# A change to a kernel

A Trainium2 kernel in raw Bass. Each change is traced through the code before it is run; then its result is given, and at the end why.

## The inputs

From the reference program:

~~~python
D_MODEL = 1024
BATCH = 1
SEQ = 512
DEPTH = 2
N_MIXERS = 2
N_LRU = (DEPTH + 1) // 2
N_FOX = DEPTH // 2
D_RNN = D_MODEL
LRU_BLOCKS = 16
LRU_BLOCK_DIM = D_RNN // LRU_BLOCKS
CONV_WIDTH = 4
LRU_C = 8.0
N_HEADS = 16
HEAD_DIM = D_MODEL // N_HEADS
Q_BLOCK = 128
D_FF = 4 * D_MODEL
EPS = 1e-6
NEG_INF = -1e30
N_A = DEPTH // 2
N_B = DEPTH - N_A
HEAD_DIM_2 = 64
N_HEADS_2 = D_MODEL // HEAD_DIM_2
N_META = 16
BLOCK = 128
PAD = BLOCK - N_META
D_DECAY_LORA = max(32, int(round(1.8 * D_MODEL ** 0.5 / 32)) * 32)
D_AAA_LORA = max(32, int(round(1.8 * D_MODEL ** 0.5 / 32)) * 32)
D_MV_LORA = max(32, int(round(1.3 * D_MODEL ** 0.5 / 32)) * 32)
D_GATE_LORA = max(32, int(round(0.6 * D_MODEL ** 0.8 / 32)) * 32)
D_FF_2 = int(math.ceil(8 * D_MODEL / 3 / 256)) * 256
CONV_WIDTH_2 = 3
GN_EPS = 64e-5
RMS_EPS = 1e-6
_drawn_inputs = setup_inputs
def setup_inputs(seed=0):
    out = dict(first_inputs(seed))
    for name, value in second_inputs(seed + 1).items():
        if name != "x":
            out[name + "_2"] = value
    return out
def setup_inputs(seed=0):
    import zlib
    import numpy as np
    out = dict(_drawn_inputs(seed))
    spreads = {}
    factors = {'mix_norm': 3.589,
     'lru_b_r': 4.889,
     'lru_b_i': 3.22,
     'fox_q_gain': 8.0,
     'fox_k_gain': 8.0,
     'norm_mix_g_2': 5.287,
     'norm_ffn_g_2': 5.079,
     'ffn_conv_b_2': 24.083,
     'rw_w1_2': 8.0,
     'rw_w2_2': 8.0,
     'rw_a0_2': 4.724,
     'rw_a1_2': 4.767,
     'rw_a2_2': 4.781,
     'rw_lnx_g_2': 64.0,
     'rw_lnx_b_2': 64.0,
     'kv_norm_g_2': 29.882,
     'final_norm_g_2': 8.089,
     'rw_kk_2': 2.825}
    for name, (base, spread) in spreads.items():
        noise = np.random.default_rng([zlib.crc32(name.encode()), seed]).standard_normal(out[name].shape)
        drawn = base * np.exp(spread * noise) if base else spread * noise
        out[name] = __import__('jax').numpy.asarray(drawn.astype(out[name].dtype))
    for name, factor in factors.items():
        out[name] = (out[name] * factor).astype(out[name].dtype)
    return out
~~~

## The kernel

This version passes the check below. Parts that the changes do not touch are left out, as marked.

~~~python
from contextlib import ExitStack
import concourse.bass as bass
from concourse import mybir
F32 = mybir.dt.float32
ALU = mybir.AluOpType
ACT = mybir.ActivationFunctionType
AX = mybir.AxisListType.X
P = 128
D = 1024
KT = D // P
SEQ = 512
META = 16
TOK = SEQ + META
HEADS = 16
HD = 64
# ... lines 16 to 26 left out
GW = 256
NB = 4
# ... lines 29 to 31 left out
        self.base = {}
    def add(self, name, readers):
        self.base[name] = len(self.readers)
        self.readers += readers
# ... lines 36 to 40 left out
        self.base = {}
    def add(self, name, units):
        self.base[name] = len(self.units)
        self.units += units
# ... lines 45 to 50 left out
def plan_product(k, name, src, cols, readers, kc=None):
    rows = src.shape[0]
# ... lines 53 to 61 left out
    norm, k.norm_due = k.norm_due, None
# ... lines 63 to 69 left out
    for n, (c, w) in enumerate(groups):
        if norm and n == 1:
            done += 1
        for k0 in range(0, nk, kc):
            nkk = min(kc, nk - k0)
            copies = []
            full = min(rows - k0 * P, nkk * P) // P
# ... lines 77 to 92 left out
    norm, head = k.norm_in[name]
    return k.psum.base[name] + f + (1 if norm and f >= head else 0)
def product(pe, k, name, rhs, ready, after=None, width=None):
    rows, nk, kc, groups = k.products[name]
# ... lines 97 to 99 left out
    for c, w in groups:
        nt = tiles(w)
        for k0 in range(0, nk, kc):
# ... lines 103 to 105 left out
            for j in range(nt):
# ... lines 107 to 110 left out
                for kk in range(nkk):
                    kt = k0 + kk
# ... lines 113 to 135 left out
def filled(eng, k, g):
    eng.wait_ge(k.full, g + 1)
def was_read(eng, k, g):
    if isinstance(g, tuple):
        eng.wait_ge(*g)
        return
    eng.wait_ge(k.read[k.psum.readers[g]], k.psum.read_out(g))
def freed(k, g, ins):
    ins.then_inc(k.read[k.psum.readers[g]], 1)
ONE, TWO, SEVEN, SIX, FOUR, FIVE, THREE = range(7)
class Steps:
    def __init__(self, sem, base):
        self.sem, self.base = sem, base
    def wait(self, eng, n):
        eng.wait_ge(self.sem, self.base + n)
def weight_steps(k, groups):
    k.n_weight_sums += 4 * groups
    return Steps(k.weight_summed, k.n_weight_sums - 4 * groups)
def input_steps(k, n):
    k.n_input_sums += n
    return Steps(k.input_summed, k.n_input_sums - n)
def plan_seven(k, name, src, pairs, row0=0, nk=None, s1_apart=True):
    nk = nk or tiles(src.shape[0])
    norm, k.norm_due = k.norm_due, None
    one = ["act"] + ["dve"] * 6
    k.psum.add(name, one[:2])
    if norm:
        k.psum.add(norm, ["act"])
    k.psum.readers += one[2:] + one * (len(pairs) - 1)
    whole = nk <= KT
    k.sevens[name] = (pairs, nk, whole, norm)
    rows = src[row0 * P:(row0 + nk) * P, :]
    units = []
    for n, (c1, c2) in enumerate(pairs):
        def until(i):
            return ("full", seventh(k, name, n, i) + 1)
        if whole:
            for c, i in ((c1, SIX), (c2, FOUR)):
                units.append(([(0, P, 0, nk, GW, rows[:, c:c + GW].rearrange("(t p) n -> p t n", p=P))], until(i)))
        else:
            for c, odd, i in ((c1, 0, SIX if s1_apart else FIVE), (c1, 1, SIX), (c2, 0, SEVEN), (c2, 1, FOUR)):
                half = rows[:, c:c + GW].rearrange("(t q p) n -> q p t n", q=2, p=P)[odd]
                units.append(([(0, P, 0, nk // 2, GW, half)], until(i)))
    k.weights.add(name, units)
    return norm
def seventh(k, name, n, i):
    return k.psum.base[name] + 7 * n + i + (1 if k.sevens[name][3] and (n or i >= SEVEN) else 0)
def weight_blocks(k, name, n):
    pairs, nk, whole, norm = k.sevens[name]
# ... lines 185 to 193 left out
def product_seven(pe, k, name, X, S, T, hw, ready, summed):
    pairs, nk, whole, norm = k.sevens[name]
    half = nk // 2
    for n in range(len(pairs)):
        a11, a12, a21, a22 = weight_blocks(k, name, n)
        s1, s2, s4 = S
# ... lines 200 to 235 left out
def weight_sums(dve, k, name, n, S, summed, part):
    a11, a12, a21, a22 = weight_blocks(k, name, n)
    s1, s2, s4 = S
    N = 4 * n
    if part in (0, "a21"):
        for b in range(4):
            block_landed(dve, k, name, n, b)
        dve.tensor_tensor(a21, a11, a21, ALU.subtract).then_inc(summed.sem, 1)
    if part in (0, "s2"):
        if n:
            filled(dve, k, seventh(k, name, n - 1, SIX))
        summed.wait(dve, N + 1)
        dve.tensor_tensor(s2, a22, a21, ALU.subtract).then_inc(summed.sem, 1)
    if part == 1:
        if n:
            filled(dve, k, seventh(k, name, n - 1, THREE))
        summed.wait(dve, N + 2)
        dve.tensor_tensor(s4, a12, s2, ALU.subtract).then_inc(summed.sem, 1)
        if s1 is None:
            filled(dve, k, seventh(k, name, n, ONE))
        dve.tensor_tensor(a11 if s1 is None else s1, s2, a11, ALU.add).then_inc(summed.sem, 1)
def in_place(X, T, a, b, hw):
    return T[3][:, a:b, :] if len(T) > 3 else X[:, 2 * a:2 * b:2, hw:2 * hw]
def input_sums(dve, X, T, a, b, hw, parts, done, which=(0, 1, 2, 3)):
    b11, b12 = X[:, 2 * a:2 * b:2, 0:hw], X[:, 2 * a:2 * b:2, hw:2 * hw]
    b21, b22 = X[:, 2 * a + 1:2 * b:2, 0:hw], X[:, 2 * a + 1:2 * b:2, hw:2 * hw]
    t1, t2, t4 = (t[:, a:b, :] for t in T[:3])
    t3 = in_place(X, T, a, b, hw)
    for i in which:
        if i:
            parts.wait(dve, done + min(i, 2))
        o, x, y, op = ((t3, b22, b12, ALU.subtract), (t2, t3, b11, ALU.add), (t4, t2, b21, ALU.subtract),
                       (t1, b22, t2, ALU.subtract))[i]
        dve.tensor_tensor(o, x, y, op).then_inc(parts.sem, 1)
NEEDS = {SEVEN: 1, SIX: 2, FOUR: 3, FIVE: 4}
def keep_first(act, k, name, n, t, hw):
    g = seventh(k, name, n, ONE)
    filled(act, k, g)
    if n:
        was_read(act, k, seventh(k, name, n - 1, THREE))
    freed(k, g, act.copy(t, k.pp[g % NB][:, :, 0:hw]))
def combine(dve, k, name, n, t, u, hw, add, before=None, middle=None, late=None):
    before = before or (lambda e, q, w: None)
    def bank(i):
        g = seventh(k, name, n, i)
        filled(dve, k, g)
        return g, k.pp[g % NB][:, :, 0:hw]
    was_read(dve, k, seventh(k, name, n, ONE))
    before(dve, (0, 0), t)
    g, y = bank(TWO)
    add(dve, (0, 0), t, y, ALU.add, g)
    g, y = bank(SEVEN)
    freed(k, g, dve.tensor_tensor(u, t, y, ALU.add))
    was_read(dve, k, g)
    g, y = bank(SIX)
    link(dve, k, dve.tensor_tensor(u, u, y, ALU.add))
    freed(k, g, dve.tensor_tensor(t, t, y, ALU.add))
    was_read(dve, k, g)
    before(dve, (1, 0), u)
    before(dve, (1, 1), u)
    g, y = bank(FOUR)
    add(dve, (1, 0), u, y, ALU.subtract, g)
    g, y = bank(FIVE)
    add(dve, (1, 1), u, y, ALU.add, None)
    freed(k, g, dve.tensor_tensor(t, t, y, ALU.add))
    was_read(dve, k, g)
    if middle:
        middle(dve)
    if late:
        late(dve)
    before(dve, (0, 1), t)
    g, y = bank(THREE)
    add(dve, (0, 1), t, y, ALU.add, g)
def halves(ap):
    return ap.rearrange("p (h n) -> p h n", h=2)
# ... lines 311 to 315 left out
    k.psum, k.weights, k.products, k.n_used = Psum(), Weights(), {}, 0
# ... lines 317 to 319 left out
        def sem(name):
            return ctx.enter_context(nc.semaphore(name))
        k.sem = sem
        k.pp = [ctx.enter_context(nc.psum_tensor(f"pp{i}", [P, 2, 512], F32)) for i in range(NB)]
# ... lines 324 to 331 left out
        k.small = sb("small", [P, 64])
        k.sq = sb("sq", [P, 3, TOK])
        k.rs = sb("rs", [P, TOK])
# ... lines 335 to 338 left out
        k.arena = sb("arena", [P, k.NA])
# ... lines 340 to 344 left out
        def work(at, *shape):
            n = 1
            for s in shape:
                n *= s
            assert at + n <= k.NW, (at, n, k.NW)
            v = k.arena[:, k.w0 + at:k.w0 + at + n]
            if len(shape) == 2:
                v = v.rearrange("p (a b) -> p a b", a=shape[0])
            if len(shape) == 3:
                v = v.rearrange("p (a b c) -> p a b c", a=shape[0], b=shape[1])
            return v
        k.work = work
        k.w_landed = [sem(f"w_landed{i}") for i in range(RING)]
        k.used = sem("w_used")
        k.full = sem("psum_full")
# ... lines 360 to 369 left out
        k.h_ready = sem("h_ready")
        k.step = sem("dve_step")
# ... lines 372 to 411 left out
def link(dve, k, ins):
    k.n_step += 1
    ins.then_inc(k.step, 1)
    dve.wait_ge(k.step, k.n_step)
def param_rows(A):
    rows = []
# ... lines 418 to 444 left out
    at, k.col, copies = 0, {}, []
# ... lines 446 to 462 left out
def pcol(k, name, t=0):
    return k.par[:, k.col[name] + t:k.col[name] + t + 1]
# ... lines 465 to 498 left out
        for p0, p1, t0, t1, w, src in copies:
# ... lines 500 to 540 left out
        def keep(at, op, base, pattern, row, fill=0.0):
# ... lines 542 to 603 left out
    n, hw = k.norms[name]
# ... lines 605 to 623 left out
def keep_roots(dve, k, name, spans, tail=False):
    g = k.psum.base[name]
    filled(dve, k, g)
    for t, (a, b) in enumerate(spans):
        if b - a < P or t == len(spans) - 1:
            break
    full = [t for t, (a, b) in enumerate(spans) if b - a == P]
    op = dve.tensor_copy(k.small[:, 50:50 + len(full)], k.pp[g % NB][:, 0, 0:P * len(full):P])
    for t, (a, b) in enumerate(spans):
        if b - a < P:
            link(dve, k, op)
            op = dve.tensor_copy(k.small[0:b - a, 50 + t:51 + t], k.pp[g % NB][0:b - a, t // 4, t % 4 * P:t % 4 * P + 1])
    if tail:
        link(dve, k, op)
        op = dve.tensor_copy(k.small[:, 50 + len(spans):51 + len(spans)], k.pp[g % NB][:, 1, 0:1])
    freed(k, g, op)
def root(act, k, name):
    g, hw = k.psum.base[name], k.norms[name][1]
    filled(act, k, g)
    freed(k, g, act.activation(halves(k.rs[:, 0:2 * hw]), k.pp[g % NB][:, :, 0:hw], ACT.Sqrt, bias=k.small[:, 40:41],
                               scale=1.0 / D))
def stage_scale(k, gains, t0, outs=None, square=False, late=False, last=False):
# ... lines 646 to 650 left out
    hw = W // 2
    k.norms[name] = (n, hw)
    k.norm_due = name
# ... lines 654 to 657 left out
    def scale(e, f):
# ... lines 659 to 693 left out
def h_tile(k, t0, src=None):
    src = src if src is not None else k.h[:, :, 1:TOK + 1]
    hw = (TOK - t0) // 2
    return lambda kt, h: src[:, kt, t0 + h * hw:t0 + (h + 1) * hw]
def h_wait(pe, k, base):
    return lambda kt: pe.wait_ge(k.h_ready, base + kt + 1)
def residual(k, name, t0, scaled=False):
    g = k.psum.base[name]
    hw = (TOK - t0) // 2
# ... lines 703 to 717 left out
def sum_pairs(k, base, X, T, hw, parts):
    def pair(e, f):
        if f % 2:
            e.wait_ge(k.h_ready, base + f + 1)
# ... lines 722 to 732 left out
def residual_adds(k, name, n, t0, hw, product=None, last=True):
    def quarter(q):
# ... lines 735 to 744 left out
    def add(e, q, w, y, op, g):
        x = quarter(q)
        ins = e.tensor_tensor(x, x, y, op)
        if g is None:
            ins.then_inc(k.x_written, 1)
        else:
            freed(k, g, ins)
        then(e, q)
    def add_scaled(e, q, w, y, op, g):
        x = quarter(q)
        ins = e.tensor_tensor(product, w, y, op)
# ... lines 756 to 761 left out
        ins = e.tensor_tensor(x, x, product, ALU.add)
        if last and q[1]:
            ins.then_inc(k.x_written, 1)
# ... lines 765 to 768 left out
def by_token(k, q, hw):
    return k.rs[:, q[1] * hw:(q[1] + 1) * hw].rearrange("p (o n) -> p o n", o=1).to_broadcast([P, 2, hw])
def stage_lru(k):
    t0, hw = META, SEQ // 2
    w_in, w_out = k.A["lru_w_in"][0], k.A["lru_w_out"][0]
    hb = k.h_base
# ... lines 775 to 779 left out
    KH = KT // 2
    T_ = [k.ring[:, 0:KH, KT + i, 0:hw] for i in range(3)]
    S_ = [k.work(i * KH * GW, KH, GW) for i in range(3)]
# ... lines 783 to 786 left out
    xb, xc, r, i, T, gate = k.xb, k.xc, k.lr, k.li, k.lT, k.lgate
# ... lines 788 to 794 left out
    def pe(e):
        product(e, k, "lru_x", h_tile(k, t0), h_wait(e, k, hb))
        turn_other_rows(e, k)
        e.wait_ge(k.wri_loaded, 64)
        for f in range(KT):
            e.wait_ge(conv, f + 1)
            for j in range(2):
# ... lines 802 to 806 left out
                mm.then_inc(k.full, 1)
        product(e, k, "lru_gate", h_tile(k, t0), lambda kt: None)
        def ready_out(i, kk):
            if i in (ONE, TWO):
                e.wait_ge(y_s, 2 * kk + i + 1)
            elif i in NEEDS:
                oin_s.wait(e, 4 * kk + NEEDS[i])
        product_seven(e, k, "lru_out", gate, S_, T_, hw, ready_out, osum_s)
    def act(e):
# ... lines 816 to 818 left out
        e.activation(le, la, ACT.Exp, scale=-1.0).then_inc(lam_s, 1)
        e.wait_ge(lam_s, 2)
        e.activation(la, le, ACT.Ln, bias=1.0).then_inc(lam_s, 1)
# ... lines 822 to 832 left out
        for f in range(KT):
            e.activation(T[:, f, :], r[:, f, :], ACT.Tanh, scale=nc8[:, f:f + 1]).then_inc(ta, 1)
            e.wait_ge(ix_s, f + 1)
            e.activation(xc[:, f, :], r[:, f, :], ACT.Exp, scale=c16[:, f:f + 1]).then_inc(ta, 1)
            e.wait_ge(ta, 3 * f + 2)
            e.activation(r[:, f, :], r[:, f, :], ACT.Exp, scale=c8[:, f:f + 1]).then_inc(ta, 1)
        for f in range(KT):
            e.wait_ge(m2_s, f + 1)
            e.activation(T[:, f, :], T[:, f, :], ACT.Sqrt).then_inc(ms_s, 1)
# ... lines 842 to 847 left out
    def dve(e):
# ... lines 849 to 880 left out
        for f in range(KT):
            e.wait_ge(ta, 3 * f + 3)
            e.scalar_tensor_tensor(T[:, f, :], xc[:, f, :], 1.0, T[:, f, :], ALU.add, ALU.mult).then_inc(m2_s, 1)
# ... lines 884 to 893 left out
        for part in range(2):
            weight_sums(e, k, "lru_out", 0, S_, osum_s, part)
        gated(KT - 1)
        for n in range(2):
            before, add = residual_adds(k, "lru_out", n, t0, hw)
            combine(e, k, "lru_out", n, to, uo, hw, add, before,
                    middle=(lambda e: weight_sums(e, k, "lru_out", 1, S_, osum_s, 0)) if n == 0 else None,
                    late=(lambda e: weight_sums(e, k, "lru_out", 1, S_, osum_s, 1)) if n == 0 else None)
# ... lines 902 to 909 left out
def stage_mlp(k, l):
    t0, hw = META, SEQ // 2
    hb = k.h_base
    NF = FF // P
    up, downs = f"mlp_up{l}", (f"mlp_down{l}a", f"mlp_down{l}b")
    norm = plan_seven(k, up, k.A["mlp_w1"][l], [(2 * n * GW + GW, 2 * n * GW) for n in range(FF // (2 * GW))])
    for i in range(2):
        plan_seven(k, downs[i], k.A["mlp_w2"][l], [(2 * n * GW + GW, 2 * n * GW) for n in range(2)], i * NF // 2, NF // 2)
    NU, KU, KD = FF // (2 * GW), KT // 2, NF // 4
    hid = k.work(0, NF, SEQ)
    at = NF * SEQ
# ... lines 921 to 925 left out
    t, u, product = (k.ring[:, i, KT:KT + 2, 0:hw] for i in range(3))
    X = k.h[:, :, 1 + t0:1 + TOK]
# ... lines 928 to 932 left out
    k.first_sums[norm] = lambda e: [weight_sums(e, k, up, 0, Su, up_s, i) for i in range(2)]
    def pe(e):
        def ready(i, kk):
            if i in (ONE, TWO):
                e.wait_ge(k.h_ready, hb + 2 * kk + i + 1)
            elif i in NEEDS:
                tu_s.wait(e, 4 * kk + NEEDS[i])
        def ready_a(i, kk):
            if i in (ONE, TWO):
                e.wait_ge(squared, kk + 1)
            elif i in NEEDS:
                td_s.wait(e, 4 * kk + NEEDS[i])
        def ready_b(i, kk):
            if i in (ONE, TWO):
                e.wait_ge(squared, NF // 4 + kk + 1)
            elif i in NEEDS:
                td_s.wait(e, 4 * KD + NEEDS[i])
# ... lines 950 to 968 left out
    def dve(e):
        def up_add(n):
            def add(e, q, w, y, op, g):
                f = pair_tile(q, n)
                ins = e.tensor_tensor(hid[:, f:f + 2, q[1] * hw:(q[1] + 1) * hw], w, y, op)
                if g is None:
                    ins.then_inc(made, 1)
                else:
                    freed(k, g, ins)
            return add
        for n in range(NU):
            combine(e, k, up, n, t, u, hw, up_add(n),
                    middle=(lambda e: weight_sums(e, k, up, n + 1, Su, up_s, 0)) if n + 1 < NU else None)
# ... lines 982 to 987 left out
        for part in range(2):
# ... lines 989 to 992 left out
        for name, sums in zip(downs, (down_s, down_sb)):
            for n in range(2):
                before, add = residual_adds(k, name, n, t0, hw, product, last=name == downs[1])
                turn = name == downs[0] and n == 1
                combine(e, k, name, n, t, u, hw, add, before, middle=(lambda e: inputs((0, 1, 2))) if turn else None)
                if n == 0:
                    for part in range(2):
                        weight_sums(e, k, name, 1, Sd, sums, part)
                elif turn:
                    inputs((3,))
                    for part in range(2):
                        weight_sums(e, k, downs[1], 0, Sd, down_sb, part)
# ... lines 1005 to 1010 left out
def plan_tokens(k, name, src, cols, spans, readers):
# ... lines 1012 to 1015 left out
    for c in groups:
        done += n
        units.append(([(0, P, 0, KT, GW, src[:, c:c + GW].rearrange("(t p) n -> p t n", p=P))], ("full", done)))
    k.weights.add(name, units)
    k.products[name] = (groups, spans, n)
def product_tokens(pe, k, name, stationary, ready):
    groups, spans, n = k.products[name]
    g, u = k.psum.base[name], k.weights.base[name]
    for c in groups:
        pe.wait_ge(k.w_landed[u % RING], k.weights.landed(u))
        for j, (a, b) in enumerate(spans):
            if j % 2 == 0:
                take(pe, k, g)
            for kt in range(KT):
                ready(kt)
                mm = pe.matmul(k.pp[g % NB][0:b - a, j % 2, 0:GW], stationary(kt, a, b), k.ring[:, u % RING, kt, 0:GW],
                               start=kt == 0, stop=kt == KT - 1)
            if j % 2 or j == len(spans) - 1:
                mm.then_inc(k.full, 1)
                g += 1
        u += 1
def read_tokens(k, name, eng, me, v, scales):
    groups, spans, n = k.products[name]
    g = k.psum.base[name]
    for c in range(len(groups)):
        for j in range(0, len(spans), 2):
            if k.psum.readers[g] == me:
                filled(eng, k, g)
                for h, (a, b) in enumerate(spans[j:j + 2]):
                    m = b - a
                    o, i, by = v[0:m, j + h, c * GW:(c + 1) * GW], k.pp[g % NB][0:m, h, 0:GW], scales[0:m, j + h:j + h + 1]
                    if me == "act":
                        op = eng.activation(o, i, ACT.Copy, scale=by)
                    else:
                        op = eng.tensor_scalar(o, i, by, None, ALU.mult)
                freed(k, g, op)
            g += 1
def stage_fox(k):
    t0, hw = META, SEQ // 2
# ... lines 1055 to 1070 stand in the diff
    KH = KT // 2
    NC = 10 * P
    at = 0
    q = k.work(at, KT, 2, SEQ); at += KT * 2 * SEQ
# ... lines 1075 to 1082 stand in the diff
    nm, tot, rt = k.rs[:, 0:64], k.rs[:, 64:128], k.rs[:, 128:192]
    rsq = k.sq
    zero, f_s, c_s, c_put, raw_s, qk_s = (k.sem("fox_" + n) for n in (
        "q_zeroed", "f_logit", "decay_ready", "decay_put", "raw_ready", "qk_ready"))
    s_full, p_s, t_full, o_full, e_s, pt_s, max_s, o_s = (k.sem("att_" + n) for n in (
        "scores", "p_ready", "turned", "o_full", "exp_done", "pt_ready", "max_ready", "o_read"))
    blocks = ((3, 0, 0, 0), (2, 1, 0, 512), (0, 1, 3 * P, 896), (1, 2, 0, 1024))
    turns = ((3, ((0, 0), (0, 1), (0, 2), (0, 3)), 0, 512),
             (4, ((1, 1), (1, 2), (1, 3), (3, 3)), 512, 1024),
             (5, ((2, 2), (2, 3)), 1024, 1280))
    put = {0: 0, 1: 512, 3: 896, 2: 1024}
    at_p = {i: c0 for i, bank, b0, c0 in blocks}
    start_early = k.psum.base["fox_out"] % NB < 2
# ... lines 1096 to 1120 stand in the diff
        e.wait_ge(qk_s, 3 * KT)
        e.wait_ge(c_put, 32)
        def scores(n):
            for j, (i, bank, b0, c0) in enumerate(blocks):
                K_ = (i + 1) * P
                if n:
                    e.wait_ge(e_s, 4 * (n - 1) + (1, 3, 3, 4)[j])
                b = k.bank[bank][:, b0:b0 + K_]
                e.matmul(b, q[:, n // 2, n % 2, i * P:K_], kT[:, n // 2, n % 2, 0:K_], start=b0 == 0, stop=False,
# ... lines 1130 to 1142 left out
        def values(f):
# ... lines 1144 to 1146 left out
            for kb in range(4):
                for p in range(2):
                    h = 2 * f + p
                    mm = e.matmul(k.bank[6 + f % 2][p * HD:(p + 1) * HD, kb * P:SEQ], v[:, kb, h * HD:(h + 1) * HD],
                                  pT[:, h % 3, put[kb]:put[kb] + SEQ - kb * P], start=kb == 0, stop=kb == 3,
# ... lines 1152 to 1160 left out
        def ready_out(i, kk):
            if i in (ONE, TWO):
                e.wait_ge(o_s, 2 * kk + i + 1 if start_early else KT)
            elif i in NEEDS:
                oin_s.wait(e, NEEDS[i])
        product_seven(e, k, "fox_out", o, So, T, hw, ready_out, osum_s)
    def act(e):
        was_read(e, k, k.psum.base["fox_f"])
        e.activation(az[0:HEADS, :], zf[0:HEADS, :], ACT.Abs, bias=k.small[0:HEADS, 48:49]).then_inc(f_s, 1)
        e.activation(zf[0:HEADS, :], zf[0:HEADS, :], ACT.Identity, bias=k.small[0:HEADS, 48:49]).then_inc(f_s, 1)
        e.wait_ge(f_s, 2)
# ... lines 1172 to 1205 stand in the diff
                K_ = (i + 1) * P
                e.wait_ge(max_s, 3 * n + bank + 1)
                if n >= 3:
                    e.wait_ge(t_full, 3 * (n - 2))
                e.activation(pr[:, n % 3, c0:c0 + K_], k.bank[bank][:, b0:b0 + K_], ACT.Exp,
                             bias=nm[:, 4 * n + j:4 * n + j + 1], accum_out=tot[:, 4 * n + j:4 * n + j + 1]).then_inc(e_s, 1)
        def copies(n):
            for j, (bank, pairs, c0, c1) in enumerate(turns):
# ... lines 1214 to 1217 left out
        e.wait_ge(qk_s, 3 * KT)
        for n in range(HEADS + 2):
            if n < HEADS:
                exps(n)
            if 0 <= n - 2 < HEADS:
                copies(n - 2)
        e.wait_ge(o_s, KT)
        for n in range(2):
            keep_first(e, k, "fox_out", n, to, hw)
    def dve(e):
# ... lines 1228 to 1269 stand in the diff
                e.wait_ge(s_full, 3 * n + bank + 1)
                op = e.tensor_reduce(nm[:, 4 * n + j:4 * n + j + 1], k.bank[bank][:, b0:b0 + (i + 1) * P], AX, ALU.max,
                                     negate=True)
                if j != 1:
                    op.then_inc(max_s, 1)
        def scale(n):
            e.wait_ge(e_s, 4 * n + 4)
            link(e, k, e.reciprocal(rt[:, 4 * n:4 * n + 4], tot[:, 4 * n:4 * n + 4]))
# ... lines 1278 to 1284 left out
        for n in range(HEADS + 5):
            if n < HEADS:
                maxima(n)
            if 0 <= n - 1 < HEADS:
                scale(n - 1)
# ... lines 1290 to 1292 left out
        weight_sums(e, k, "fox_out", 0, So, osum_s, "a21")
        input_sums(e, o, T, 0, KH, hw, oin_s, 0, (0, 1))
        weight_sums(e, k, "fox_out", 0, So, osum_s, "s2")
        weight_sums(e, k, "fox_out", 0, So, osum_s, 1)
        input_sums(e, o, T, 0, KH, hw, oin_s, 0, (2, 3))
        for n in range(2):
            before, add = residual_adds(k, "fox_out", n, t0, hw)
            combine(e, k, "fox_out", n, to, uo, hw, add, before,
                    middle=(lambda e: weight_sums(e, k, "fox_out", 1, So, osum_s, 0)) if n == 0 else None,
                    late=(lambda e: weight_sums(e, k, "fox_out", 1, So, osum_s, 1)) if n == 0 else None)
    def pool(e):
        for g in x_before:
            was_read(e, k, g)
        e.memset(q, 0.0).then_inc(zero, 1)
        e.memset(kT, 0.0).then_inc(zero, 1)
        for p in range(2):
            r = (1 - p) * HD
            e.wait_ge(zero, 2 + p)
            e.memset(q[r:r + 1, :, p, :], 1.0).then_inc(zero, 1)
        e.wait_ge(t_full, 3 * HEADS)
        e.memset(k.h[:, :, 0:1], 0.0).then_inc(zero, 1)
        e.wait_ge(zero, 5)
# ... lines 1315 to 1318 left out
def stage_rwkv_project(k):
    hw = TOK // 2
    A = k.A
    NG = D // GW
    n_norm = k.n_norm
    k.n_norm += 1
    norm = f"norm{n_norm}"
# ... lines 1326 to 1329 left out
    plan_product(k, "rw_k0", A["rw_wk_2"][0], [(0, 2 * GW)], "act")
# ... lines 1331 to 1365 left out
    (rooted, h_s, xx_s, mix_s, kk_s, sqk_s, root_s, kn_s, cum_s, ex_s, m_s, rk_s, fin_s, bb_s, rest_s) = (
        k.sem("rw_" + n) for n in (
            "rooted", "normed", "shift_ready", "mix_ready", "kk_ready", "kk_square", "kk_root", "kk_normed",
            "cum_ready", "exp_ready", "factor_ready", "rk_ready", "inputs_ready", "b_ready", "rest_ready"))
# ... lines 1370 to 1391 left out
    def pe(e):
        def ready(i):
            return lambda kt: e.wait_ge(mix_s, KT * i + kt + 1)
        def pair_sum(g, t):
# ... lines 1396 to 1398 left out
            mm.then_inc(k.full, 1)
        def first_half():
# ... lines 1401 to 1405 left out
            for kt in range(KT):
                e.wait_ge(mix_s, kt + 1)
                for f in range(4):
# ... lines 1409 to 1411 left out
                    if kt == KT - 1:
                        mm.then_inc(k.full, 1)
# ... lines 1414 to 1426 left out
        for kt in range(KT):
            e.wait_ge(mix_s, 3 * KT + 2 * kt + 2)
# ... lines 1429 to 1434 left out
        mm.then_inc(k.full, 1)
        was_read(e, k, g)
        for u in range(NG):
            w = k.weights.base["rw_up"] + u
            e.wait_ge(k.w_landed[w % RING], k.weights.landed(w))
            for j in range(2):
                for i in range(2):
                    take(e, k, up_tile(i, 2 * u + j))
                for half in range(2):
                    for i in range(2):
# ... lines 1445 to 1447 left out
                        if half:
                            mm.then_inc(k.full, 1)
# ... lines 1450 to 1454 left out
    def act(e):
        e.preload_act_table_set("natural_log_exp_and_others")
        for f in range(KT):
# ... lines 1458 to 1460 left out
            e.activation(k.sq[:, f % 2 if f else 2, :], k.x[:, f, :], ACT.Square).then_inc(k.sq_ready, 1)
# ... lines 1462 to 1465 left out
        e.activation(k.rs[:, :], k.rs[:, :], ACT.Exp, scale=-0.5).then_inc(rooted, 1)
# ... lines 1467 to 1471 left out
        for u in range(NG):
            for f in (2 * u, 2 * u + 1):
# ... lines 1474 to 1476 left out
                e.activation(k.sq[:, f % 3, :], kn[:, f, :], ACT.Square).then_inc(sqk_s, 1)
            for f in (2 * u, 2 * u + 1):
                read(v_tile(f), v[:, f, :])
            for f in (2 * u, 2 * u + 1):
                t = spare[f % 4]
                was_read(e, k, sum_tile(f))
                e.activation(t, t, ACT.Ln).then_inc(root_s, 1)
                e.wait_ge(root_s, 2 * f + 1)
                e.activation(t, t, ACT.Exp, scale=-0.5).then_inc(root_s, 1)
# ... lines 1486 to 1501 left out
        for f in range(KT):
# ... lines 1503 to 1507 left out
            e.activation(spare[j], cums[j], ACT.Exp, scale=-DECAY).then_inc(ex_s, 1)
            e.activation(spare[2 + j], cums[j], ACT.Exp, scale=DECAY).then_inc(ex_s, 1)
            was_read(e, k, up_tile(1, f))
            e.activation(ms[j], a[:, f, :], ACT.Identity, scale=pcol(k, "rw_ka", f), bias=rest[:, f:f + 1]).then_inc(m_s, 1)
            read(r_tile(f), r[:, f, :])
    def dve(e):
# ... lines 1514 to 1516 left out
        def normed(f):
            was_read(e, k, src[f])
            e.scalar_tensor_tensor(h[:, f, :], k.x[:, f, :], pcol(k, "norm_mix0", f), k.rs[:, :], ALU.mult, ALU.mult).then_inc(h_s, 1)
        last = [B["rw_k1"] + 4, B[f"rw_v{NG - 1}"] + 2, B["rw_g1"] + 2]
        def mix(i, f):
# ... lines 1522 to 1525 left out
            if 12 <= n < 3 * KT + 12:
                e.wait_ge(k.full, last[(n - 12) // KT])
# ... lines 1528 to 1537 left out
        def unit(f):
            e.wait_ge(root_s, 2 * f + 2)
# ... lines 1540 to 1548 left out
        def scaled(f):
            was_read(e, k, k_tile(f))
            e.tensor_scalar(kn[:, f, :], kk_[:, f, :], pcol(k, "rw_kk", f), None, ALU.mult).then_inc(kk_s, 1)
# ... lines 1552 to 1608 left out
    def pool(e):
        for f in range(1, KT - 1):
# ... lines 1611 to 1613 left out
            e.tensor_tensor(k.sq[:, 2, :], k.sq[:, 2, :], k.sq[:, f % 2, :], ALU.add).then_inc(k.sq_added, 1)
# ... lines 1615 to 1629 left out
    at = 0
# ... lines 1631 to 1657 left out
    def cols(i, f, c, before=0, n=CH):
# ... lines 1659 to 1671 left out
    def narrow(bank, at=0):
# ... lines 1673 to 2032 left out
def stage_rwkv_out(k):
    hw = TOK // 2
    y, yb, mg = k.rw_s, k.rw_y, k.rw_mg
    NG = D // GW
# ... lines 2037 to 2050 left out
    sq_s, root_s, y_s = (k.sem("gn_" + n) for n in ("square", "root", "gated"))
    KH = KT // 2
    o_s, t_s = weight_steps(k, 2), input_steps(k, 4 * KH)
    T = [k.work(i * KH * hw, KH, hw) for i in range(3)]
    t, u_ = (k.work(3 * KH * hw + i * 2 * hw, 2, hw) for i in range(2))
    rs = k.work(KT * TOK, 4, TOK)
    sq = k.work(KT * TOK + 4 * TOK, 4, TOK)
    S = [k.work(2 * KT * TOK + i * KH * GW, KH, GW) for i in range(3)]
# ... lines 2059 to 2082 left out
    def act(e):
# ... lines 2084 to 2092 left out
        for u in range(NG):
            for f in (2 * u, 2 * u + 1):
# ... lines 2095 to 2098 left out
                freed(k, g, e.activation(halves(rs[:, f % 4, :]), k.pp[g % NB][:, :, 0:hw], ACT.Ln, bias=k.small[:, 41:42],
                                         scale=1.0 / HD))
# ... lines 2101 to 2111 left out
    def dve(e):
# ... lines 2113 to 2135 left out
        for n in range(2):
# ... lines 2137 to 2140 left out
            combine(e, k, "rw_o", n, t, u_, hw, add, before,
                    middle=(lambda e: weight_sums(e, k, "rw_o", 1, S, o_s, 0)) if n == 0 else None,
                    late=(lambda e: weight_sums(e, k, "rw_o", 1, S, o_s, 1)) if n == 0 else None)
    plan_pairs(k, "rw_o", False)
    return Stage(pe, act, dve)
def stage_ffn(k, l):
    hw = TOK // 2
    hb = k.h_base
    NF = FF2 // P
    NU = FF2 // GW
    up, down = f"ffn_up{l}", f"ffn_down{l}"
    norm = plan_seven(k, up, k.A["ffn_up_2"][l], [(FF2 + n * GW, n * GW) for n in range(NU)])
# ... lines 2153 to 2155 left out
    at = 0
# ... lines 2157 to 2168 left out
    X = k.h[:, :, 1:TOK + 1]
# ... lines 2170 to 2175 left out
    k.first_sums[norm] = lambda e: [weight_sums(e, k, up, 0, Su, up_s, i) for i in range(2)]
# ... lines 2177 to 2216 left out
    def dve(e):
        e.wait_ge(pad, 1)
        def store(n):
            def add(e, q, w, y, op, g):
                i = slot(n, q[0], 0)
                o = ub[:, i:i + 2, 2 + q[1] * hw:2 + (q[1] + 1) * hw]
                ins = e.tensor_tensor(o, w, y, op)
                if g is None:
                    link(e, k, ins)
                else:
                    freed(k, g, ins)
                    was_read(e, k, g)
                ins = e.tensor_tensor(o, o, by_token(k, q, hw), ALU.mult)
                if q[1]:
                    ins.then_inc(second if q[0] else first, 1)
# ... lines 2232 to 2240 left out
        for n in range(NU):
            combine(e, k, up, n, t, u, hw, store(n),
                    middle=(lambda e: weight_sums(e, k, up, n + 1, Su, up_s, 0)) if n + 1 < NU else None)
# ... lines 2244 to 2290 left out
    for kt in range(KT):
# ... lines 2292 to 2299 left out
def stage_stick(k):
    hw = TOK // 2
    hb = k.h_base
    A = k.A
    spans = [(t * P, min((t + 1) * P, TOK)) for t in range(5)]
    PAIRS = [(2 * n * GW + GW, 2 * n * GW) for n in range(2)]
    norm = plan_seven(k, "sb_q", A["sb_wq_2"][0], PAIRS)
# ... lines 2307 to 2313 left out
    KH = KT // 2
    KP = 5 * P
    NL, NH = 416, 928
    at = KT * TOK
    q = k.work(at, KT, TOK); at += KT * 2 * TOK
    kT = k.work(at, KT, KP); at += KT * KP
    v = k.work(at, 5, D); at += 5 * D
    o = k.work(at, KT, TOK); at += KT * TOK
    at_v = at - KT * TOK - 5 * D
    S = [k.work(at_v + i * KH * GW, KH, GW) for i in range(3)]
    T = [k.work(at - KT * TOK + i * KH * hw, KH, hw) for i in range(4)]
# ... lines 2325 to 2328 left out
    X = k.h[:, :, 1:TOK + 1]
# ... lines 2330 to 2347 left out
    def first_sums(e):
        weight_sums(e, k, "sb_q", 0, S, q_sums, "a21")
        e.wait_ge(k.h_ready, hb + KT)
        input_sums(e, X, T[:3], 0, KH, hw, q_in, 0, (0, 1))
        weight_sums(e, k, "sb_q", 0, S, q_sums, "s2")
        weight_sums(e, k, "sb_q", 0, S, q_sums, 1)
        input_sums(e, X, T[:3], 0, KH, hw, q_in, 0, (2, 3))
    k.first_sums[norm] = first_sums
# ... lines 2356 to 2359 left out
    before = list(k.x_before)
# ... lines 2361 to 2367 left out
    def pe(e):
        def ready(base, sem, parts):
            def f(i, kk):
                if i in (ONE, TWO):
                    if sem is not None:
                        e.wait_ge(sem, base + 2 * kk + i + 1)
                else:
                    if i in NEEDS:
                        parts.wait(e, NEEDS[i])
# ... lines 2377 to 2389 left out
        def score(u, i):
            n, parts = u // 2, HIGH if u % 2 else LOW
            c, b, t0, t1 = parts[i]
# ... lines 2393 to 2535 left out
    def dve(e):
        def q_add(n):
            def add(e, quarter, w, y, op, g):
                f, cols = pair_tile(quarter, n), slice(quarter[1] * hw, (quarter[1] + 1) * hw)
                ins = e.tensor_tensor(product_, w, y, op)
                if g is None:
                    link(e, k, ins)
                else:
                    freed(k, g, ins)
                    was_read(e, k, g)
                link(e, k, e.scalar_tensor_tensor(q[:, f:f + 2, cols], product_, HD ** -0.5, by_token(k, quarter, hw),
                                                  ALU.mult, ALU.mult))
            return add
        def k_add(n):
            def add(e, quarter, w, y, op, g):
                f = pair_tile(quarter, n)
                out = kT[:, f:f + 2, quarter[1] * hw:(quarter[1] + 1) * hw]
                ins = e.tensor_tensor(out, w, y, op)
                if g is None:
                    link(e, k, ins)
                else:
                    freed(k, g, ins)
                    was_read(e, k, g)
                e.tensor_tensor(out, out, by_token(k, quarter, hw), ALU.mult)
# ... lines 2560 to 2563 left out
        combine(e, k, "sb_q", 0, ta, ua, hw, q_add(0), middle=lambda e: weight_sums(e, k, "sb_q", 1, S, q_sums, 0),
                late=lambda e: weight_sums(e, k, "sb_q", 1, S, q_sums, 1))
        combine(e, k, "sb_q", 1, ta, ua, hw, q_add(1), middle=lambda e: k_inputs((0, 1, 2)))
        for part in range(2):
# ... lines 2568 to 2657 left out
    norm, k.norm_due = k.norm_due, None
# ... lines 2659 to 2664 left out
    hb = k.h_base
# ... lines 2666 to 2728 left out
    k.norm_due, k.norm_in, k.norms, k.norm_order, k.after_tile = None, {}, {}, {}, {}
    k.sevens, k.first_sums, k.n_x, k.n_weight_sums, k.n_input_sums = {}, {}, 0, 0, 0
    k.hold = {}
    plan_params(k)
    at = 0
# ... lines 2734 to 2790 left out
~~~

## The check

Each version is built for the chip and then run in the instruction-level simulator with its race detector on. The run must end, and the outputs must be finite and agree with the reference within bounds. A version can fail by a data race, a semaphore race, a deadlock, NaN or inf, wrong values, a read of memory that it has not written, or a refusal by the build. The simulator fills memory that was never written with NaN and refuses most reads of bytes that still belong to an earlier tile.

## Change 1, to the kernel above

~~~diff
--- before.py
+++ after.py
@@ -1055,16 +1055,17 @@
     w_in, w_out = k.A["fox_w_in"][0], k.A["fox_w_out"][0]
     hb = k.h_base
     spans = [(META + t * P, META + (t + 1) * P) for t in range(4)]
-    NG = 2 * D // GW
+    NQ = D // GW
+    norm = k.norm_due
     plan_product(k, "fox_f", w_in, [(3 * D, 3 * D + HEADS)], "dve")
-    for u in range(NG):
-        plan_product(k, f"fox_qk{u}", w_in, [(u * GW, (u + 1) * GW)], "dve")
-        if u:
-            k.psum.add(f"fox_sum{u - 1}", ["act"] * 2)
+    for n in range(NQ):
+        plan_seven(k, f"fox_qk{n}", w_in, [(2 * n * GW + GW, 2 * n * GW)])
+        if n:
+            k.psum.add(f"fox_sum{n - 1}", ["act"] * 4)
     k.psum.add("fox_roots", ["dve"])
     rspans = [(t * P, (t + 1) * P) for t in range(4)]
     plan_tokens(k, "fox_va", w_in, (2 * D, 2 * D + D // 2), spans, ["act", "dve"])
-    k.psum.add(f"fox_sum{NG - 1}", ["act"] * 2)
+    k.psum.add(f"fox_sum{NQ - 1}", ["act"] * 4)
     plan_tokens(k, "fox_vb", w_in, (2 * D + D // 2, 3 * D), spans, ["act", "dve"])
     last_tile = len(k.psum.readers)
     plan_seven(k, "fox_out", w_out, [(2 * n * GW + GW, 2 * n * GW) for n in range(2)])
@@ -1075,8 +1076,9 @@
     kT = k.work(at, KT, 2, SEQ); at += KT * 2 * SEQ
     v = k.work(at, 4, D); at += 4 * D
     o = k.work(at, KT, SEQ); at += KT * SEQ
-    raw = k.work(at, 4, SEQ)
-    sq = k.work(at + 4 * SEQ, 4, SEQ)
+    raw = k.work(at, 8, SEQ)
+    sq = o[:, 4:8, :]
+    tq, uq = (k.sq[:, 2, 0:SEQ].rearrange("p (j n) -> p j n", j=2), o[:, 3, :].rearrange("p (j n) -> p j n", j=2))
     pT = k.work(at, 3, NC)
     pr = k.arena[:, k.h0:k.h0 + 3 * NC].rearrange("p (s n) -> p s n", s=3)
     zf, az, c = o[:, 0, :], o[:, 1, :], o[:, 2, :]
@@ -1096,25 +1098,42 @@
     T = [k.ring[:, 0:KH, KT + i, 0:hw] for i in range(3)]
     So = [k.work(i * KH * GW, KH, GW) for i in range(3)]
     to, uo = (k.work(3 * KH * GW + i * 2 * hw, 2, hw) for i in range(2))
+    at_v = 2 * KT * 2 * SEQ
+    Sq = [k.work(at_v + i * KH * GW, KH, GW) for i in range(3)]
+    Tq = T + [k.work(at_v + 3 * KH * GW, KH, hw)]
+    X = k.h[:, :, 1 + t0:1 + TOK]
+    qsum_s, qin_s = [weight_steps(k, 1) for n in range(NQ)], input_steps(k, 4)
     osum_s, oin_s = weight_steps(k, 2), input_steps(k, 4)
+    scaled_s, root_s = k.sem("fox_raw_scaled"), k.sem("fox_head_root")
+    def first_sums(e):
+        weight_sums(e, k, "fox_qk0", 0, Sq, qsum_s[0], "a21")
+        e.wait_ge(k.h_ready, hb + KT)
+        input_sums(e, X, Tq, 0, KH, hw, qin_s, 0, (0, 1))
+        weight_sums(e, k, "fox_qk0", 0, Sq, qsum_s[0], "s2")
+        weight_sums(e, k, "fox_qk0", 0, Sq, qsum_s[0], 1)
+        input_sums(e, X, Tq, 0, KH, hw, qin_s, 0, (2, 3))
+    k.first_sums[norm] = first_sums
     def pe(e):
         product(e, k, "fox_f", h_tile(k, t0), h_wait(e, k, hb))
-        def sums(u):
-            for j in range(2):
-                t, g = 2 * u + j, k.psum.base[f"fox_sum{u}"] + j
+        def sums(n):
+            for j in range(4):
+                t, g = 4 * n + j, k.psum.base[f"fox_sum{n}"] + j
                 take(e, k, g)
                 e.wait_ge(raw_s, t + 1)
                 for h in range(2):
                     mm = e.matmul(k.pp[g % NB][:, h, 0:hw], k.pair[:, :], sq[:, t % 4, h * hw:(h + 1) * hw],
                                   start=True, stop=True)
                 mm.then_inc(k.full, 1)
-        for u in range(NG):
-            product(e, k, f"fox_qk{u}", h_tile(k, t0), lambda kt: None)
-            if u:
-                sums(u - 1)
+        def ready_qk(i, kk):
+            if i in NEEDS:
+                qin_s.wait(e, NEEDS[i])
+        for n in range(NQ):
+            product_seven(e, k, f"fox_qk{n}", X, Sq, Tq, hw, ready_qk, qsum_s[n])
+            if n:
+                sums(n - 1)
         turn_roots(e, k, "fox_roots", rspans)
         product_tokens(e, k, "fox_va", lambda kt, a, b: k.h[:, kt, 1 + a:1 + b], lambda kt: None)
-        sums(NG - 1)
+        sums(NQ - 1)
         product_tokens(e, k, "fox_vb", lambda kt, a, b: k.h[:, kt, 1 + a:1 + b], lambda kt: None)
         for g in range(last_tile - NB, last_tile):
             was_read(e, k, g)
@@ -1172,34 +1191,38 @@
         e.activation(az[0:HEADS, :], az[0:HEADS, :], ACT.Exp, scale=-1.0).then_inc(f_s, 1)
         e.wait_ge(f_s, 3)
         e.activation(az[0:HEADS, :], az[0:HEADS, :], ACT.Ln, bias=1.0).then_inc(f_s, 1)
-        def roots(u):
-            for j in range(2):
-                t, g = 2 * u + j, k.psum.base[f"fox_sum{u}"] + j
+        def roots(n):
+            for j in range(4):
+                t, g = 4 * n + j, k.psum.base[f"fox_sum{n}"] + j
                 filled(e, k, g)
-                if t >= 3:
-                    need(e, t - 3)
-                freed(k, g, e.activation(halves(rsq[:, t % 3, 0:SEQ]), k.pp[g % NB][:, :, 0:hw], ACT.Sqrt,
+                if t >= 2:
+                    need(e, t - 2)
+                freed(k, g, e.activation(halves(rsq[:, t % 2, 0:SEQ]), k.pp[g % NB][:, :, 0:hw], ACT.Ln,
                                          bias=k.small[:, 40:41], scale=1.0 / HD))
+                was_read(e, k, g)
+                e.activation(rsq[:, t % 2, 0:SEQ], rsq[:, t % 2, 0:SEQ], ACT.Exp, scale=-0.5).then_inc(root_s, 1)
         def need(e, t):
             e.wait_ge(qk_s, t + 1 if t < KT else KT + 2 * (t - KT + 1))
-        for u in range(NG):
-            for j in range(2):
-                t, g = 2 * u + j, k.psum.base[f"fox_qk{u}"] + j
-                was_read(e, k, g)
-                if t >= 4:
-                    gs = k.psum.base[f"fox_sum{(t - 4) // 2}"] + t % 2
-                    e.wait_ge(k.full, gs + 1)
-                e.activation(sq[:, t % 4, :], raw[:, t % 4, :], ACT.Square).then_inc(raw_s, 1)
-            if u == 2:
+        for n in range(NQ):
+            if n:
+                was_read(e, k, seventh(k, f"fox_qk{n - 1}", 0, THREE))
+            keep_first(e, k, f"fox_qk{n}", 0, tq, hw)
+            if n == 2:
                 e.wait_ge(c_s, 1)
                 e.wait_ge(zero, 4)
                 for p in range(2):
                     e.dma_start(kT[(1 - p) * HD:(1 - p) * HD + 1, :, p, :], c[p:HEADS:2, :]).then_inc(c_put, 16)
-            if u:
-                roots(u - 1)
+            if n:
+                roots(n - 1)
+            for j in range(4):
+                t = 4 * n + j
+                e.wait_ge(scaled_s, 2 * n + j // 2 + 1)
+                if n:
+                    filled(e, k, k.psum.base[f"fox_sum{n - 1}"] + j)
+                e.activation(sq[:, t % 4, :], raw[:, t % 8, :], ACT.Square).then_inc(raw_s, 1)
         was_read(e, k, k.psum.base["fox_roots"])
         read_tokens(k, "fox_va", e, "act", v, k.small[:, 50:55])
-        roots(NG - 1)
+        roots(NQ - 1)
         read_tokens(k, "fox_vb", e, "act", v[:, :, D // 2:D], k.small[:, 50:55])
         def exps(n):
             for j, (i, bank, b0, c0) in enumerate(blocks):
@@ -1228,42 +1251,57 @@
         g = k.psum.base["fox_f"]
         filled(e, k, g)
         freed(k, g, e.tensor_tensor(halves(zf[0:HEADS, :]), k.pp[g % NB][0:HEADS, :, 0:hw], halves(k.rs[0:HEADS, 0:SEQ]), ALU.mult))
-        e.wait_ge(f_s, 4)
-        link(e, k, e.tensor_scalar(zf[0:HEADS, :], zf[0:HEADS, :], -1.0, 0.0, ALU.mult, ALU.max))
-        link(e, k, e.tensor_tensor(zf[0:HEADS, :], zf[0:HEADS, :], az[0:HEADS, :], ALU.add))
-        link(e, k, e.memset(az[0:HEADS, :], 1.0))
-        e.tensor_tensor_scan(c[0:HEADS, :], az[0:HEADS, :], zf[0:HEADS, :], 0.0, ALU.mult, ALU.add).then_inc(c_s, 1)
-        e.wait_ge(zero, 4)
-        link(e, k, e.tensor_scalar(k.small[:, 42:43], pcol(k, "fox_q_gain"), HD ** -0.5, None, ALU.mult))
-        def take_raw(u):
-            for j in range(2):
-                t, g = 2 * u + j, k.psum.base[f"fox_qk{u}"] + j
-                filled(e, k, g)
-                freed(k, g, e.tensor_tensor(halves(raw[:, t % 4, :]), k.pp[g % NB][:, :, 0:hw], halves(k.rs[:, 0:SEQ]), ALU.mult))
-                was_read(e, k, g)
-        take_raw(0)
-        for u in range(NG):
-            if u + 1 < NG:
-                take_raw(u + 1)
-            if u == NG - 1:
-                keep_roots(e, k, "fox_roots", rspans)
-                was_read(e, k, k.psum.base["fox_roots"])
-                read_tokens(k, "fox_va", e, "dve", v, k.small[:, 50:55])
-            for j in range(2):
-                t, g = 2 * u + j, k.psum.base[f"fox_sum{u}"] + j
-                was_read(e, k, g)
-                link(e, k, e.reciprocal(rsq[:, t % 3, 0:SEQ], rsq[:, t % 3, 0:SEQ]))
+        def decay():
+            e.wait_ge(f_s, 4)
+            link(e, k, e.tensor_scalar(zf[0:HEADS, :], zf[0:HEADS, :], -1.0, 0.0, ALU.mult, ALU.max))
+            link(e, k, e.tensor_tensor(zf[0:HEADS, :], zf[0:HEADS, :], az[0:HEADS, :], ALU.add))
+            link(e, k, e.memset(az[0:HEADS, :], 1.0))
+            e.tensor_tensor_scan(c[0:HEADS, :], az[0:HEADS, :], zf[0:HEADS, :], 0.0, ALU.mult, ALU.add).then_inc(c_s, 1)
+            e.wait_ge(zero, 4)
+            link(e, k, e.tensor_scalar(k.small[:, 42:43], pcol(k, "fox_q_gain"), HD ** -0.5, None, ALU.mult))
+        def raw_add(n):
+            def add(e, quarter, w, y, op, g):
+                f = (4 * n + (0 if quarter[0] else 2)) % 8
+                out = raw[:, f:f + 2, quarter[1] * hw:(quarter[1] + 1) * hw]
+                ins = e.tensor_tensor(out, w, y, op)
+                if g is None:
+                    link(e, k, ins)
+                else:
+                    freed(k, g, ins)
+                    was_read(e, k, g)
+                ins = e.tensor_tensor(out, out, by_token(k, quarter, hw), ALU.mult)
+                if quarter[1]:
+                    ins.then_inc(scaled_s, 1)
+            return add
+        def next_weights(n, part):
+            def f(e):
+                filled(e, k, seventh(k, f"fox_qk{n}", 0, THREE if part else SIX))
+                weight_sums(e, k, f"fox_qk{n + 1}", 0, Sq, qsum_s[n + 1], part)
+            return f if n + 1 < NQ else None
+        def normed(n):
+            for t in range(4 * n, 4 * n + 4):
+                e.wait_ge(root_s, t + 1)
                 if t < KT:
-                    op0 = e.scalar_tensor_tensor(q[0:HD, t, 0, :], raw[0:HD, t % 4, :], k.small[0:HD, 42:43],
-                                                 rsq[0:HD, t % 3, 0:SEQ], ALU.mult, ALU.mult)
+                    op0 = e.scalar_tensor_tensor(q[0:HD, t, 0, :], raw[0:HD, t % 8, :], k.small[0:HD, 42:43],
+                                                 rsq[0:HD, t % 2, 0:SEQ], ALU.mult, ALU.mult)
                     link(e, k, op0)
-                    e.scalar_tensor_tensor(q[HD:P, t, 1, :], raw[HD:P, t % 4, :], k.small[HD:P, 42:43],
-                                           rsq[HD:P, t % 3, 0:SEQ], ALU.mult, ALU.mult).then_inc(qk_s, 1)
+                    e.scalar_tensor_tensor(q[HD:P, t, 1, :], raw[HD:P, t % 8, :], k.small[HD:P, 42:43],
+                                           rsq[HD:P, t % 2, 0:SEQ], ALU.mult, ALU.mult).then_inc(qk_s, 1)
                 else:
                     for p in range(2):
                         rows = slice(p * HD, (p + 1) * HD)
-                        e.scalar_tensor_tensor(kT[rows, t - KT, p, :], raw[rows, t % 4, :], pcol(k, "fox_k_gain")[rows, :],
-                                               rsq[rows, t % 3, 0:SEQ], ALU.mult, ALU.mult).then_inc(qk_s, 1)
+                        e.scalar_tensor_tensor(kT[rows, t - KT, p, :], raw[rows, t % 8, :], pcol(k, "fox_k_gain")[rows, :],
+                                               rsq[rows, t % 2, 0:SEQ], ALU.mult, ALU.mult).then_inc(qk_s, 1)
+        for n in range(NQ):
+            combine(e, k, f"fox_qk{n}", 0, tq, uq, hw, raw_add(n), middle=next_weights(n, 0), late=next_weights(n, 1))
+            if n == 0:
+                decay()
+            else:
+                normed(n - 1)
+        keep_roots(e, k, "fox_roots", rspans)
+        was_read(e, k, k.psum.base["fox_roots"])
+        read_tokens(k, "fox_va", e, "dve", v, k.small[:, 50:55])
+        normed(NQ - 1)
         read_tokens(k, "fox_vb", e, "dve", v[:, :, D // 2:D], k.small[:, 50:55])
         def maxima(n):
             for j, (i, bank, b0, c0) in enumerate(blocks):
~~~

### Trace

1. Hunks in order.
 - Planning: `fox_qk0..3` become `plan_seven` with one pair each; each `fox_sum` has 4 ACT groups; `norm` is captured before `fox_f` is planned.
 - Buffers: `raw` has 8 slots, `sq = o[:, 4:8]`, `tq` is `k.sq` slot 2, `uq` is `o[:, 3]`.
 - New: `Sq`, `Tq`, `X`, `qsum_s`, `qin_s`, two semaphores, `first_sums`; PE runs `product_seven` and `sums` over four tiles.
 - ACT: `roots` uses Ln and Exp with two `rsq` slots; `keep_first`, then the squares.
 - DVE: `decay`, `raw_add`, `next_weights`, `normed`, `combine`.

2. Space. `q` and `kT` take 8192 each, so `v` starts at 16384, which equals `at_v = 2 * KT * 2 * SEQ`. `Sq` is 3·4·256 = 3072 and `Tq[3]` 1024, together 4096, exactly `v`. `raw` is 4096 words, the same as the old `raw` plus `sq`. `o` slots: zf 0, az 1, c 2, uq 3, sq 4 to 7. These `o` slots do not overlap.

3. PSUM order. Plan: fox_f (and norm), qk0(7), qk1(7), sum0(4), qk2(7), sum1(4), qk3(7), sum2(4), roots, va(4), sum3(4), vb. PE issues the same order. The group count goes from 16+16 = 32 to 28+16 = 44, a shift of 12, which is 0 mod NB = 4, so `start_early` and later banks keep their parity. Weight units were 8 and are 4·2 = 8. The ring position is unchanged.

4. Is the norm claimed twice? `plan_product` of `fox_f` takes `k.norm_due`; the later `plan_seven` calls see None, so `seventh` adds nothing. `norm` was read before that, so `k.first_sums[norm]` has the proper key. The call site is left out; `stage_stick` registers an equally shaped function.

5. Do the first sums overwrite live data? The a21 step touches ring weights after `block_landed`. Then `e.wait_ge(k.h_ready, hb + KT)` comes before any write to `Tq` or `Sq`. All of h needs the final x, which follows the last MLP product, so PE has left that arena region. Pool's memsets of `q` and `kT` cover only 0 to 16384.

6. Step counts. `qsum_s` has four bases of 4 steps, followed by `osum_s`; DVE executes qk0, qk1, qk2, qk3, then out, in that order. Within one: a21 (1), s2 (2), s4 (3), s1 (4). `input_sums` runs parts 0,1 then 2,3 with waits 1, 2, 2, total 4, matching `input_steps(k, 4)`. PE waits `NEEDS` up to 4 and ONE and TWO need only h, which `fox_f` already waited for through `h_wait`.

7. Can `Sq` be replaced too early? Each name has n = 0, so the `if n` guards in `weight_sums` do not fire. `next_weights` supplies them: part 0 waits SIX full of qk n, the reader of s2; part 1 waits THREE full, after FIVE and THREE read s1 and s4. `late` sits before `bank(THREE)`, but PE's THREE needs only the bank of group +2 (SEVEN), already freed. No cycle arises. The PE lines that pair S with each product are left out.

8. Tile mapping. `c1` is the second 256 columns and feeds output block 0; `c2` feeds block 1. This follows from a21 and a22 being released at FOUR under `c2`. `raw_add` puts quarter[0] = 0 at 4n+2 and quarter[0] = 1 at 4n, which agrees. Adds come in the order (0,0), (1,0), (1,1), (0,1). `scaled_s` thus reaches 2n+1 with tiles 4n, 4n+1 and 2n+2 with the other two. ACT waits `2 * n + j // 2 + 1`: the same values. The (x,0) multiply precedes the increment on the same FIFO engine, and its own input is waited for through `was_read` or `link`.

9. `tq`. ACT writes `k.sq[:, 2]`. For n = 1 to 3 it first waits `was_read(... THREE)` of n−1, the last DVE read of `t`. At n = 0 the norm's squares were consumed before ACT could take its root. `rsq` now uses slots 0 and 1 only, so it never meets `tq`. ACT's reuse of slot t%2 waits `need(e, t - 2)`: t = 2 waits qk_s 1, t = 9 waits tile 7 at 8, t = 10 waits tile 8 at 10, t = 15 waits tile 13 at 20. These match the increments, one per q tile and two per k tile.

10. Ln then Exp in place: is the read of Ln's output ordered? `freed(k, g, ...)` increments and `was_read(e, k, g)` waits on it, then Exp increments `root_s`; DVE waits t+1. The value is (sum/64 + eps)^−½, the same as square root and reciprocal. The removed reciprocal is no longer needed.

11. `raw` and `sq` reuse. n = 2 overwrites raw 0..3; DVE has issued `normed(0)` before combine 2, and the ACT squares finished before the root that `normed(0)` waited for. n = 3 over 4..7 follows `normed(1)` likewise. Square n = 1 on sq[j] waits `filled` of sum0 + j, the PE reader. DVE also waited for each root.

12. Deadlock by hand, first trip: ACT does the f_s work after DVE reads fox_f, keeps ONE, DVE combines qk0 and sums qk1's weights, ACT squares 0..3. DVE `decay` waits f_s 4, already issued, and pool's zero 4. Middle: PE qk1, sum0; ACT keeps ONE of qk1, then `roots(0)`; at t = 2 it needs `normed` of tile 0, which DVE performs after combine 1, and combine 1 needs from ACT only ONE. Squares of n = 1 then release sum1 later. The wait for `c_s` at n = 2 is served by `decay` after combine 0.

13. Last trip: ACT `roots(2)`, squares 12..15, then fox_roots; DVE combine 3, `normed(2)`, `keep_roots`, va, `normed(3)`, vb; PE sum2, roots, va, sum3, vb. Each engine's order is compatible. `v` is written only after a va group is full, so after PE's last read of `Sq` and `Tq[3]`. `pT` over `raw` and `o` over `sq` come after `qk_s` reaches 24.

14. Operand legality: every new DVE operation has at most one PSUM input, `by_token` is a read broadcast, the DVE outputs lie in SBUF. Ln and Exp are legal ACT functions. Rounding grows a little through the seven-product form, in a place with query and key gains of 8; other projections, such as `fox_out`, already carry it.

15. Weighing. No fault was found on the printed lines. The riskiest new access is the overwrite of `Sq` for the next group while PE may read it, closed by `filled(e, k, seventh(k, f"fox_qk{n}", 0, THREE if part else SIX))`. The remaining doubt is the left-out call site of `first_sums`, the hidden PE waits and the accuracy. The forecast is a pass.

Verdict before the run: it passes the check (chance of passing: 77 in 100).

### Result

The version failed with a data race.

~~~text
RaceCondition: Single-core race (core 0)
WRITE(arena) without proper synchronization with prior op READ(arena) which is DVE instruction #445, but this WRITE is only synchronized with DVE instructions through #444.
Prior Instruction I-16834 : DVE TensorScalarPtr wait:S[dve_step]>=112 out=[dt.float32@arena_set+2849928:[[44232, 64], [1, 512]]] in=[dt.float32@arena_set+2872456:[[44232, 64], [1, 512]], dt.float32@small_set+4138:[[64, 64], [1, 1]], dt.float32@sq_set+101904:[[1584, 64], [1, 512]]] op0=AluOpType.mult reverse0=False op1=AluOpType.mult reverse1=False apply_transpose=False is_tensor_scalar_addr=False is_scalar_tensor_tensor=True is_tensor_tensor_scan=False negate_second_output=False  update:S[fox_qk_ready]++1
Current Instruction I-16837 : DVE TensorTensor wait:S[psum_full]>=165 out=[dt.float32@arena_set+41096:[[44232, 128], [512, 2], [1, 256]]] in=[dt.float32@sq_set+1056:[[1584, 128], [1, 512]], dt.float32@pp0_set:[[1024, 128], [512, 2], [1, 256]]] op=AluOpType.add  update:S[read_by_dve]++1
~~~

## Trying a fix

The prior instruction, DVE #445, is the upper-row query operation of `normed(0)` for t = 3. It starts at partition 64; 2872456 - 64 * 44232 = 41608, its `raw` read. The current write starts at 41096, one 512-word tile lower, and covers 256 words in each of two tiles: slots 2 and 3. That is quarter (0, 0) of `combine` for n = 2, since (4 * 2 + 2) % 8 = 2. `op0` is linked, which covers #444, but #445 only increments `qk_s`, and DVE never waits for it. Step 11 relied on issue order, which does not cover a pending read on the same engine. The eight-slot reuse in `raw_add` set it off. Group 3 meets tile 7 likewise. A repair can make DVE wait for all of `normed(n - 2)`, a count of 4 * (n - 1), before `combine`; one line there serves both groups.

~~~diff
--- before.py
+++ after.py
@@ -1294,4 +1294,6 @@
                                                rsq[rows, t % 2, 0:SEQ], ALU.mult, ALU.mult).then_inc(qk_s, 1)
         for n in range(NQ):
+            if n > 1:
+                e.wait_ge(qk_s, 4 * (n - 1))
             combine(e, k, f"fox_qk{n}", 0, tq, uq, hw, raw_add(n), middle=next_weights(n, 0), late=next_weights(n, 1))
             if n == 0:
~~~

Before groups 2 and 3 the new wait asks for 4 and 8, exactly the query increments that `normed(0)` and `normed(1)` have already issued on DVE. It covers the last reads of tiles 3 and 7, adds no increment and depends on no later work, so it cannot deadlock. The key tiles written by groups 2 and 3 are not overwritten by another group. What remains is a later race that the first one hid, left-out lines, or accuracy; a pass is likely. Chance of passing: 83 in 100.

The patched version passed the check.

The pass confirms that the wait orders the reported reuse. It cures the fault that the message reports, and the change's plan stays whole. The wait at n = 3 was not tested alone, and the patched version was not run on a chip. "DVE never waits for it" is false: `normed(1)` waits `root_s` at 6, behind ACT's `need(e, 3)`, but after the write.

## Why change 1 failed

The rule behind the message is that an earlier DVE read counts as finished only if a wait or an explicit drain covers it; queue order does not.

The old `take_raw` wrote one slot at a time. First came the slot whose reader a later `link` covered; its own `was_read` then covered the last reader before the second slot was written.

On a chip this pair is likely harmless. By the model in the Trainium skill's page "VectorE: DVE Perf Modes", the last read of `normed(0)` leaves its SBUF start quadrant at 2 and the add starts at 0, so the add is held until earlier Vector instructions finish. That is a model, and no chip run is shown.

The trace in hindsight. Step 11 went wrong. It visited the right place and closed it with "DVE has issued `normed(0)` before combine 2", and closed n = 3 "likewise". Issue order was taken for completion.

The printed code showed the gap. `was_read` for ONE and `filled` for TWO are the only waits before the first add of `combine`, and they concern ACT and PE work that does not depend on `normed(0)` having finished its last tile. Putting the two-slot write next to the last reader would have shown the overlap.

Step 15 then named the `Sq` overwrite as the riskiest access and passed over `raw`. The counts in steps 3, 6 and 9 hold on recount.

To carry over. When a buffer's writes are widened from one slot to several, find the last same-engine reader of every slot covered and the wait or explicit drain that proves it finished; a reader that increments a semaphore for another engine is not ordered with the next write by that increment alone; a wait before the write must depend on it, directly or through the other engine, or an explicit drain must stand between them.
